# A change to a kernel

A Trainium2 kernel in raw Bass. Each change is traced through the code before it is run; then its result is given, and at the end why.

## The inputs

From the reference program:

~~~python
D_MODEL = 1024
BATCH = 1
SEQ = 512
DEPTH = 1
HEAD_DIM = 64
ROPE_THETA = 10000.0
RMS_EPS = 1e-6
NEG_INF = -1e30
Q_BLOCK = 64
A_HEADS = 8
IDX_HEADS = 8
IDX_DIM = 32
DSA_TOPK_MAX = 256
B_HEADS = 8
B_KV_HEADS = 2
B_GROUP = B_HEADS // B_KV_HEADS
CMP_LEN = 32
CMP_STRIDE = 16
CMP_HIDDEN = 128
SLC_LEN = 64
SLC_TOPN = 16
WINDOW = 512
N_GROUPS = 4
EXPERTS_PER_GROUP = 8
N_EXPERTS = N_GROUPS * EXPERTS_PER_GROUP
TOP_K_INNER = 2
D_EXPERT = 256
MOE_BLOCK = 256
IN_SPLITS = (A_HEADS * HEAD_DIM, HEAD_DIM, HEAD_DIM, IDX_HEADS * IDX_DIM, IDX_DIM, IDX_HEADS,
             B_HEADS * HEAD_DIM, 6 * B_KV_HEADS * HEAD_DIM, 3 * B_HEADS, D_MODEL, D_MODEL)
IN_WIDTH = sum(IN_SPLITS)
SPLIT_POINTS = tuple(int(v) for v in np.cumsum(IN_SPLITS)[:-1])
DEPTH_2 = 2
MIX_WIDTH = D_MODEL
ATT_WIDTH = MIX_WIDTH // 2
FOURIER_WIDTH = MIX_WIDTH - ATT_WIDTH
N_HEADS = 8
HEAD_DIM_2 = ATT_WIDTH // (2 * N_HEADS)
V_HEAD_DIM = 2 * HEAD_DIM_2
N_FGROUPS = 4
Q_BLOCK_2 = 128
def setup_inputs(seed=0):
    out = dict(first_inputs(seed))
    for name, value in second_inputs(seed + 1).items():
        if name != "x":
            out[name + "_2"] = value
    return out
def setup_inputs(seed=0):
    import zlib
    import numpy as np
    out = dict(_drawn_inputs(seed))
    spreads = {}
    factors = {'pe_k': 8.0,
     'b_group': 8.0,
     'b_expert': 8.0,
     'norm_final': 2.699,
     'ln_in_g_2': 5.126,
     'ln_in_b_2': 3.022,
     'subln_g_2': 38.45,
     'b_f_2': 34.529,
     'ln1_g_2': 3.953,
     'ln1_b_2': 3.587,
     'ln2_g_2': 3.871,
     'ln2_b_2': 10.131}
    for name, (base, spread) in spreads.items():
        noise = np.random.default_rng([zlib.crc32(name.encode()), seed]).standard_normal(out[name].shape)
        drawn = base * np.exp(spread * noise) if base else spread * noise
        out[name] = jnp.asarray(drawn.astype(out[name].dtype))
    for name, factor in factors.items():
        out[name] = (out[name] * factor).astype(out[name].dtype)
    return out
~~~

## The kernel

This version passes the check below. Parts that the changes do not touch are left out, as marked.

~~~python
from contextlib import ExitStack
import math
import numpy as np
import concourse.bass as bass
from concourse import mybir
F32 = mybir.dt.float32
F32R = mybir.dt.float32r
I32 = mybir.dt.int32
U32 = mybir.dt.uint32
ALU = mybir.AluOpType
ACT = mybir.ActivationFunctionType
AX = mybir.AxisListType.X
P = 128
# ... lines 14 to 26 left out
RAW = 4
# ... lines 28 to 30 left out
class Memory:
    def __init__(self, nc):
        self.nc, self.n = nc, 0
        self.base = (nc.sbuf_base + 63) // 64 * 64
        self.size = (nc.sbuf_usable_end - self.base) // 32 * 8
        self.pos = 0
    def place(self, dt, *dims):
# ... lines 38 to 43 left out
        assert self.pos <= self.size, (self.pos, self.size)
# ... lines 45 to 47 left out
        elif len(dims) == 3:
# ... lines 49 to 53 left out
    def f(self, *dims):
        return self.place(F32, *dims)
# ... lines 56 to 58 left out
    def __init__(self, e, sem, n=0):
        self.e, self.sem, self.n = e, sem, n
    def wait(self, back=0):
# ... lines 62 to 68 left out
def weight_chunks(io):
    chunks, at, twins = [], {}, {}
# ... lines 71 to 88 left out
            add(f"down{x - 1}", io["w_down"][x - 1], 2, 1, [0], 1024, "(p k) n -> p k n")
    for l in range(2):
        for n, c in enumerate((0, 512, 1024, 256, 768, 1280, 1536, 1792)):
            add(f"mix{l}", io["w_in_2"][l], 8, 4, [c], 256)
        add(f"dft{l}", io["c_dft"], 4, 2, [0], 512)
        wo = io["w_o_2"][l].rearrange("(k p) n -> p k n", p=P)
        at[f"wo{l}"] = len(chunks)
        for c in (0, 512):
            for k in (4, 6, 0, 2):
                chunks.append((wo[:, k:k + 2, c:c + 512], 2, 512))
        at[f"gu{l}"] = len(chunks)
        for f in range(0, 2816, 256):
            add("_", io["w_gu_2"][l], 8, 4, [f], 256)
            add("_", io["w_gu_2"][l], 8, 4, [2816 + f], 256)
# ... lines 103 to 110 stand in the diff
    while i < n:
        cells = PAIRS[(i - first) // 2 % len(PAIRS)] if first <= i < end else SINGLES[i % RAW]
        loads.append((i, cells, max((held[c] for c in cells if c in held), default=None)))
        landed[cells[0]] = landed.get(cells[0], 0) + 1
        for c in cells:
            held[c] = i
            place.append((c, cells[0], 16 * landed[cells[0]]))
            i += 1
    return loads, place, landed
def halves_places(n, apart, whole):
    place, before, last, r = [], [], {}, 0
    for i in range(n):
        if i in whole:
            place.append(None)
# ... lines 125 to 132 left out
def build_program(nc, io):
    with ExitStack() as ctx:
        sems = {}
        goes_on = {
            "ya0": ("x0", 16), "ya1": ("x1", 16), "ya2": ("x2", 16), "ya3": ("x3", 16),
            "ya4": ("gs0", 80), "ya5": ("gs1", 80), "h22": ("gs0", 64), "h23": ("gs1", 64), "ya6": ("gs2", 64), "ya7": ("gs3", 64), "h20": ("gl0", 64), "h21": ("gl1", 64),
            "g2": ("g1", 16), "wf": ("g1", 32), "gF": ("pos", 16), "bf": ("pos", 32), "gL": ("pe", 32), "gO": ("pe", 64),
            "wr": ("w1k", 16), "sg": ("w1k", 48), "br": ("w1v", 16), "c1": ("w1v", 48), "x": ("invf", 16), "gD": ("invf", 32),
            "lp": ("w2", 48), "out": ("x0", 32),
            "m_s": ("at_s", 96), "m_m": ("at_m", 96), "m_x": ("at_x", 96), "m_r": ("at_r", 96), "m_t": ("at_t", 96), "m_h": ("at_h", 96),
            "m_l": ("at_l", 96), "m_pv": ("at_pv", 96), "tr_v": ("at_p", 96), "tr_h1": ("aq_dup", 21), "jb_mm": ("aq_tr", 21),
# ... lines 144 to 155 left out
        for i, (name, _) in enumerate(products):
# ... lines 157 to 159 left out
        met = {}
        def sem(name):
            name = goes_on.get(name, (name,))[0]
            if name not in sems:
                sems[name] = ctx.enter_context(nc.semaphore("s_" + name))
            return sems[name]
        def at(name, n=0):
            return sem(name), goes_on.get(name, (name, 0))[1] + n
        M = Memory(nc)
        ti = M.place(I32, 96)
        bank = [ctx.enter_context(nc.psum_tensor(f"b{i}", [P, 512], F32)) for i in range(8)]
        H2 = nc.dram_tensor("s_h2", [S, D], F32).ap()
        GT = nc.dram_tensor("s_gt", [16, P, S], F32).ap()
        Y2 = nc.dram_tensor("s_y2", [2 * S, D], F32).ap()
        chunks, CH, twins = weight_chunks(io)
# ... lines 175 to 181 stand in the diff
            assert i not in WHOLE
            return i + 1 if i < CH["up0"] else i + 1 - len(WHOLE)
        ident = M.f(P)
        zeros = M.f(256)
        mneg = M.f(4)
        eps = M.f(4)
        raw2 = [M.f(2, 1024) for _ in range(2)]
        raw = [x[:, i, :] for x in raw2 for i in range(2)]
        DUP = [M.f(512) for _ in range(2)]
        ring0 = M.pos
        whi = [M.r(1024) for _ in range(HL)]
        wlo = [M.r(1024) for _ in range(HL)]
        FX = M.pos
        PJ = M.f(4, 2240)
# ... lines 196 to 216 left out
        M.pos = HT1
# ... lines 218 to 231 left out
        M.pos = TM1
# ... lines 233 to 240 left out
        M.pos = AT0
        PTb = [(M.r(4, 512), M.r(4, 512))]
        assert M.pos <= TM1
        M.pos = VE1
# ... lines 245 to 249 left out
        OAB = M.size - 8192 - (M.base + 4 * M.size - LINE_AT) % LINE // 4
        assert M.pos <= OAB
        M.pos = OAB
        OA = (M.r(4, 512), M.r(4, 512))
        OB = (M.r(4, 512), M.r(4, 512))
        M.pos = ring0
        PTb.append((M.r(4, 512), M.r(4, 512)))
        M.pos = FX
# ... lines 258 to 262 left out
        assert M.pos <= OAB
        M.pos = X1E
        late2 = [M.f(2, 1024) for _ in range(4)]
        H2E = M.pos
        late2 = [M.f(2, 1024) for _ in range(3)] + late2
        XN0 = M.pos
        M.pos = X1E
        XTO = [(M.r(8, 128), M.r(8, 128)) for _ in range(2)]
        ATO = (M.r(2, 128), M.r(2, 128))
        M.pos = XN0
        XN2 = [M.f(1024) for _ in range(4)]
        XG, YS = XN2[0:2], XN2[2:4]
# ... lines 275 to 277 left out
        M.pos = HT0
# ... lines 279 to 283 left out
        assert M.pos <= HT0 + 3072
        M.pos = HT0 + 3072
        st2 = M.f(16)
# ... lines 287 to 296 left out
        IOM = M.f(32)
        TKS = M.f(4, 4)
        OE = M.f(16)
        OI = M.f(16, 10)
        IOF = M.f(10)
        OIi = M.f(16, 10).bitcast(I32)
        UTr, ONr, ASr = M.r(128), M.r(128), M.r(4, 32)
        XT = [M.f(8, CAP) for _ in range(2)]
        SG = [M.f(256) for _ in range(2)]
        AT = [M.f(2, CAP) for _ in range(2)]
        assert M.pos <= OAB
        M.line()
        OW0 = M.pos
        OW = [M.f(2, 512) for _ in range(2)]
# ... lines 311 to 323 stand in the diff
        lnb = M.f(64)
        LNT = M.f(4, 2, 8)
        small = M.f(64)
        bdo = M.f(8)
        qsc = M.f(8)
        lamb = M.f(8)
        LPm = M.f(4, 32)
        subg = M.f(4)
        bfc = M.f(8)
        NHhi, NHlo = M.r(8, 512), M.r(8, 512)
        LAY = M.pos
        st3 = small[:, 0:16]
        YA = [M.f(1024) for _ in range(8)]
        scr3 = M.f(1024)
        M.pos = LAY
# ... lines 339 to 355 left out
        M.pos = PT0
        c1, wf = M.f(256), M.f(512)
        M.pos = EE0 + 2048
        C1s, wfR = (M.r(256), M.r(256)), (M.r(512), M.r(512))
        M.pos = EE0
        gO, bO = M.f(1024), M.f(1024)
        M.pos = LAY
# ... lines 363 to 366 left out
        M.pos = UU0
        gD, bD = M.f(1024), M.f(1024)
        assert M.pos <= M.size
        M.pos = XS
# ... lines 371 to 374 left out
        def meet(e):
            met[e] = met.get(e, 0) + 4
            e.drain().then_inc(sem("meet"), 1)
            e.wait_ge(sem("meet"), met[e])
        def view(x, i):
            _, a, b = chunks[i]
            return x[:, 0:a * b].rearrange("p (a b) -> p a b", a=a)
        def flat(x, i):
            return x[:, 0:chunks[i][1] * chunks[i][2]]
        def load_chunks(e, first, end):
            for i, cells, before in LOADS:
                if not first <= i < end:
                    continue
                if before in WHOLE:
# ... lines 389 to 397 stand in the diff
                if len(cells) == 1:
                    e.dma_start(view(raw[cells[0]], i), chunks[i][0]).then_inc(sem(f"w_raw{cells[0]}"), 16)
                else:
                    _, a, b = chunks[i]
                    d = raw2[cells[0] // 2].rearrange("p a b -> p (a b)").rearrange("p (a b) -> p a b", a=2 * a)
                    e.dma_start(d, twins[i]).then_inc(sem(f"w_raw{cells[0]}"), 16)
        halved = {"hi": 0, "lo": 0}
        def hi_to(e, n):
            while halved["hi"] < n:
                i = halved["hi"]
                halved["hi"] += 1
                if i in WHOLE:
                    continue
                cell, of, n_landed = RX[i]
                e.wait_ge(*at(f"w_raw{of}", n_landed))
                if HB[i] is not None:
                    e.wait_ge(*at("w_used", HB[i] + 1))
                e.activation(flat(whi[HX[i]], i), flat(raw[cell], i), ACT.Copy).then_inc(sem("w_hi"), 1)
# ... lines 416 to 426 left out
        def landed_chunk(e, i):
            cell, of, n_landed = RX[i]
            e.wait_ge(*at(f"w_raw{of}", n_landed))
            return view(raw[cell], i)
# ... lines 431 to 434 left out
        def gemm_tail(e, name, units, xhi, xlo, banks, behind):
            w = [chunk(e, i) for i, _ in units]
            for t in range(NT):
                sl = slice(t * P, t * P + P)
                for n, (i, ks) in enumerate(units):
# ... lines 440 to 443 left out
                    if t == 3:
                        m.then_inc(sem("w_used"), 1)
# ... lines 446 to 448 left out
        def gemm_tok(e, name, c0, xhi, xlo, kt, width, banks, free, after=None, tail=0, behind=None):
            for j in range(len(banks)):
                last = tail if j == len(banks) - 1 else 0
                for s in range(kt // 2 - last):
# ... lines 453 to 463 left out
                    m.then_inc(sem("w_used"), 1)
# ... lines 465 to 469 left out
        def tok_done(e, name, c0, kt, j, t):
            if t < 3:
                e.wait_ge(*at("mm_" + name, 3 * j + t + 1))
            else:
                e.wait_ge(*at("w_used", c0 + (j + 1) * (kt // 2)))
        def gemm_feat(e, name, c0, xhi, xlo, kt, bs, free, after=None):
            for s in range(kt // 4):
# ... lines 477 to 486 left out
                m.then_inc(sem("w_used"), 1)
                if after:
                    after(e, s)
        def feat_halves(e, name, c0, xhi, xlo, bs, u, amid):
# ... lines 491 to 502 left out
            m.then_inc(sem("w_used"), 2)
        def turn_pe(e, u, t, src, banks):
            for g in range(2):
                b = banks[2 * (t % 2) + g]
                if t > 1:
                    e.wait_ge(*(at("tr_lo", 8 * u + 2 * (t - 2) + g + 1) if u < 2 else at("tr_v", 8 * (u - 2) + 2 * (t - 2) + g + 1)))
# ... lines 509 to 522 left out
        def gained_act(e, n, t, hi, banks):
            for g in range(2):
# ... lines 525 to 530 left out
                m.then_inc(sem("tr_v"), 1)
            e.wait_ge(*at("tr_v", 8 * n + 2 * t + 1))
            e.activation(hi[:, 0:4, t * P:t * P + P], EV[0].rearrange("p (k n) -> p k n", k=4), ACT.Copy).then_inc(sem("tr_hi"), 1)
        def gained_hi(e, n, t, hi):
            e.wait_ge(*at("tr_v", 8 * n + 2 * t + 2))
# ... lines 536 to 641 left out
        def scalar_norm1(e):
            for t in (0, 2):
                e.dma_start(X[:, t, :], xv[:, t, :]).then_inc(sem(f"x{t}"), 16)
            e.dma_start(g1, io["norm_mix"].partition_broadcast(P)).then_inc(sem("g1"), 16)
# ... lines 646 to 804 left out
        def tensor_compress(e, step):
# ... lines 806 to 817 left out
            elif step % 3 == 1:
# ... lines 819 to 843 left out
        def vector_compress(e, step):
# ... lines 845 to 861 left out
            elif step == 2:
# ... lines 863 to 866 left out
            elif step == 5:
# ... lines 868 to 892 left out
        def scalar_proj(e):
# ... lines 894 to 914 left out
            for u in range(16):
# ... lines 916 to 918 left out
                if u % 2 == 1:
                    for f in range(2):
# ... lines 921 to 923 left out
                        else:
                            e.wait_ge(*at("w_used", c0 + u + 1))
# ... lines 926 to 1123 left out
        def att_free(e, p):
            k, n, _ = preps[p]
            if n >= 3:
                e.wait_ge(*at("at_s", 4 * (kv_last(n - 3) if k == "kv" else q_last(n - 3)) + 4))
# ... lines 1128 to 1155 left out
        def att_pv(e, x):
# ... lines 1157 to 1163 left out
            if kt == 0:
                e.wait_ge(*at("at_l", 4 * b + 4))
# ... lines 1166 to 1178 left out
        def tensor_attention(e):
            for p in range(3):
                att_turn(e, p)
            for i in range(NB + 9):
                if i < NB:
# ... lines 1184 to 1187 left out
                    if i >= 2:
                        e.wait_ge(*at("at_m", i - 1))
# ... lines 1190 to 1192 left out
                    e.matmul(bank[SBK[i % 2]][:, 0:w], q, kl[:, 0:w], start=False, stop=True).then_inc(sem("at_s"), 1)
                k = i - 4
                if 0 <= k < NB:
                    e.wait_ge(*at("at_p", k + 1))
                    if k >= 3:
                        e.wait_ge(*at("at_l", k - 2))
                    for kt in range(k % 4 + 1):
                        m = e.transpose(bank[TBK[k % 3]][:, kt * P:kt * P + P], Ebuf[k % 4][:, kt * P:kt * P + P], ident)
                    m.then_inc(sem("at_t"), 1)
# ... lines 1202 to 1206 left out
        def scalar_attention(e):
# ... lines 1208 to 1210 left out
            for i in range(NB + 9):
                k = i - 5
                if 0 <= k < NB:
                    b, qt = k // 4, k % 4
                    e.wait_ge(*at("at_t", k + 1))
                    if b >= 2:
                        e.wait_ge(*at("at_pv", 4 * (b - 2) + qt + 1))
                    e.activation(PTb[b % 2][0][:, 0:qt + 1, qt * P:qt * P + P],
                                 bank[TBK[k % 3]][:, 0:(qt + 1) * P].rearrange("p (k n) -> p k n", n=P), ACT.Copy).then_inc(sem("at_h"), 1)
                k = i - 1
                if 0 <= k < NB:
                    w, c = (k % 4 + 1) * P, k % 8
                    e.wait_ge(*at("at_m", k + 1))
                    e.activation(Ebuf[k % 4][:, 0:w], Ebuf[k % 4][:, 0:w], ACT.Exp, bias=sm[:, 0, c:c + 1], scale=-1.0,
                                 accum_out=sm[:, 1, c:c + 1]).then_inc(sem("at_x"), 1)
# ... lines 1226 to 1235 left out
        def vector_attention(e):
# ... lines 1237 to 1239 left out
            for i in range(NB + 9):
                k = i - 1
                if 0 <= k < NB:
# ... lines 1243 to 1245 left out
                    e.wait_ge(*at("at_s", k + 1))
                    if k >= 4:
                        e.wait_ge(*at("at_t", k - 3))
                    e.tensor_tensor_reduce(Ebuf[k % 4][:, 0:w], bank[SBK[k % 2]][:, 0:w], m, 1.0, 3e38, ALU.add, ALU.min,
                                           sm[:, 0, c:c + 1]).then_inc(sem("at_m"), 1)
                k = i - 2
                if 0 <= k < NB:
                    c = k % 8
                    e.wait_ge(*at("at_x", k + 1))
                    e.reciprocal(sm[:, 2, c:c + 1], sm[:, 1, c:c + 1]).then_inc(sem("at_r"), 1)
                k = i - 5
                if 0 <= k < NB:
                    b, qt = k // 4, k % 4
                    ph, pl = [x[:, 0:qt + 1, qt * P:qt * P + P] for x in PTb[b % 2]]
                    e.wait_ge(*at("at_h", k + 1))
                    e.tensor_tensor(pl, bank[TBK[k % 3]][:, 0:(qt + 1) * P].rearrange("p (k n) -> p k n", n=P), fr(ph),
                                    ALU.subtract).then_inc(sem("at_l"), 1)
# ... lines 1263 to 1272 left out
        def gpsimd_attention(e):
            for p in range(3):
                att_dup(e, p)
            for i in range(NB + 9):
# ... lines 1277 to 1279 left out
                if 0 <= k < NB:
                    w, c = (k % 4 + 1) * P, k % 8
                    gate = branches[k // 4][7]
                    e.wait_ge(*at("at_r", k + 1))
                    e.tensor_scalar(Ebuf[k % 4][:, 0:w], Ebuf[k % 4][:, 0:w], sm[:, 2, c:c + 1],
                                    1.0 if gate is None else GNS[:, k % 4, gate:gate + 1], ALU.mult, ALU.mult).then_inc(sem("at_p"), 1)
# ... lines 1286 to 1305 left out
        def scalar_merge(e):
# ... lines 1307 to 1321 left out
            e.dma_start(g2, io["norm_ffn"].partition_broadcast(P)).then_inc(sem("g2"), 16)
            e.dma_start(wg, io["w_group"].rearrange("(p k) n -> p k n", p=P)).then_inc(sem("wr"), 16)
            e.dma_start(we, io["w_expert"].rearrange("(p k) n -> p k n", p=P)).then_inc(sem("wr"), 16)
            e.dma_start(br[:, 0:4], io["b_group"].partition_broadcast(P)).then_inc(sem("br"), 16)
            e.dma_start(br[:, 4:36], io["b_expert"].partition_broadcast(P)).then_inc(sem("br"), 16)
            hi_to(e, CH["wout"] + 8)
        def vector_merge(e):
            c0 = CH["branch"]
            for i in range(4):
# ... lines 1331 to 1334 left out
                for f in range(2):
                    k = 2 * i + f
                    c = Chain(e, *at("mg_v", 5 * k))
                    e.wait_ge(*(at("mm_mg", 2 * i + 1) if f == 0 else at("w_used", c0 + 2 * i + 1)))
                    c.inc(e.tensor_tensor(MM[f][:, 0, :], bank[o + f][:, :], g[:, f, :], ALU.mult))
                    e.wait_ge(*(at("mm_mg", 2 * i + 2) if f == 0 else at("w_used", c0 + 2 * i + 2)))
# ... lines 1341 to 1361 left out
        def scalar_square(e, j, t):
# ... lines 1363 to 1365 left out
            e.activation(DUP[t % 2], X1[:, t, 512 * j:512 * j + 512], ACT.Square, scale=1.0 / 32.0, accum_out=st2[:, 12 - 4 * j + t:13 - 4 * j + t]).then_inc(sem("rms_sq"), 1)
# ... lines 1367 to 1376 left out
        def tensor_normed_turn(e, t):
            e.wait_ge(*at("n2_x", 4 + t + 1))
            for g in range(2):
# ... lines 1380 to 1382 left out
                for k in range(4):
                    m = e.transpose(bank[b][:, k * P:k * P + P], XN2[t][:, (4 * g + k) * P:(4 * g + k + 1) * P], ident)
# ... lines 1385 to 1388 left out
            if t == 0:
                e.wait_ge(*at("rt_g", 15))
            for k in range(8):
                m = e.matmul(bank[4][:, 64 * t:64 * t + 36], H2T[t % 2][:, k, :], wr[:, k, :], start=k == 0, stop=k == 7)
            m.then_inc(sem("lg_mm"), 1)
        def gained(e, j, t):
            h = slice(64 * j, 64 * j + 64)
            view = lambda x: x.rearrange("q (p k) -> q p k", k=8)[:, h, :]
            e.wait_ge(*at("mg_x1", 4 * j + t + 1))
            e.tensor_tensor(XN2[t].rearrange("q (k p) -> q p k", k=8)[:, h, :], view(X1[:, t, :]), view(g2), ALU.mult).then_inc(sem("n2_x"), 1)
        def mean_square(e, t):
            e.wait_ge(*at("rms_sq", 8 + t + 1))
            e.scalar_tensor_tensor(out=st2[:, 4 + t:5 + t], in0=st2[:, 12 + t:13 + t], scalar=1e-6, in1=st2[:, 8 + t:9 + t],
                                   op0=ALU.add, op1=ALU.add).then_inc(sem("rms_ms"), 1)
        def normed(e, t):
            e.wait_ge(*at("rms_rs", 4 + t + 1))
            e.wait_ge(*at("tr_pe", 8 + 2 * t + 2))
            e.tensor_scalar(XN2[t], XN2[t], st2[:, t:t + 1], None, ALU.mult).then_inc(sem("n2_xn"), 1)
        def store_normed(e, t):
            e.wait_ge(*at("n2_xn", t + 1))
            e.dma_start(H2[t * P:t * P + P, :], XN2[t]).then_inc(normed_stored(t)[0], 16)
        def scalar_route(e):
            for t in range(NT):
                scalar_square(e, 0, t)
            for t in range(3):
                scalar_square(e, 1, t)
            scalar_normed_turn(e, 0)
            scalar_normed_turn(e, 1)
            scalar_square(e, 1, 3)
            scalar_normed_turn(e, 2)
            store_normed(e, 0)
            store_normed(e, 1)
            scalar_normed_turn(e, 3)
            store_normed(e, 2)
            store_normed(e, 3)
# ... lines 1424 to 1432 stand in the diff
            return x.unsqueeze(2).broadcast_to([P, x.shape[1], n])
        def i3(n, m=4):
            return IO128[:, 0:n].unsqueeze(1).broadcast_to([P, m, n])
        def e4(x):
            return x.rearrange("p t (g i) -> p t g i", g=4)
        def spread(x):
            return x.unsqueeze(2).broadcast_to([P, 4, 4, 8])
        gl, el = LG[:, :, 0:4], LG[:, :, 4:36]
        goh, oh1, oh2, e2, em8, a8 = r3(0, 4), r3(1, 8), r3(2, 8), r3(5, 8), r3(6, 8), r3(12, 8)
        tmp, em, RK = r3(3), r3(4), r3(7)
        OH, RR = RS[:, 8:10, :], RS[:, 14:16, :]
        gx, gidx, gsum, gp, m1, i1, m2, i2, ex, dm, wa, wb = [s4[:, i, :] for i in range(12)]
        slot, col = [s4[:, 12 + 2 * i:14 + 2 * i, :].rearrange("p k t -> p (k t)") for i in range(2)]
        WK = s4[:, 18:20, :]
# ... lines 1447 to 1462 left out
        def vector_route(e):
# ... lines 1464 to 1476 left out
            normed(e, 0)
            normed(e, 1)
# ... lines 1479 to 1482 left out
            normed(e, 2)
# ... lines 1484 to 1490 left out
            for t in range(NT):
                e.wait_ge(*at("rms_rs", 4 + t + 1))
                m = e.scalar_tensor_tensor(out=LG[:, t, :], in0=bank[4][:, 64 * t:64 * t + 36], scalar=st2[:, t:t + 1], in1=br, op0=ALU.mult, op1=ALU.add)
# ... lines 1494 to 1498 left out
            c.wait()
            c.inc(e.tensor_tensor(e4(em), e4(el), goh.unsqueeze(3).broadcast_to([P, 4, 4, 8]), ALU.mult))
            c.wait()
            c.inc(e.tensor_reduce(em8, em.rearrange("p t (g i) -> p t i g", g=4), AX, ALU.add))
            vector_first_of(e, c, em8, 8, m1, i1, oh1, r3(3, 8))
            c.wait()
            c.inc(e.scalar_tensor_tensor(out=e2, in0=oh1, scalar=-3e30, in1=em8, op0=ALU.mult, op1=ALU.add))
            vector_first_of(e, c, e2, 8, m2, i2, oh2, r3(3, 8))
            c.wait()
            c.inc(e.tensor_tensor(a8, oh1, oh2, ALU.add))
            c.wait()
            gs = goh.unsqueeze(3).broadcast_to([P, 4, 4, 8])
            c.inc(e.tensor_tensor(e4(ASr), gs, spread(a8), ALU.mult))
            assert c.n == 20, c.n
# ... lines 1513 to 1519 stand in the diff
            for k in range(2):
                for x in range(2):
                    c.inc(e.tensor_tensor(RH[:, k, x, :].rearrange("p (t n) -> p t n", t=4), OH[:, k, :].rearrange("p (t n) -> p t n", t=4),
                                          bc(TKS[:, 2 * x + k, :], 32), ALU.mult))
            e.wait_ge(*at("rank", 1))
            c.inc(e.tensor_tensor(RR, OH, bank[6][:, 0:128].unsqueeze(1).broadcast_to([P, 2, 128]), ALU.mult))
            c.wait()
            c.inc(e.tensor_reduce(slot, RR.rearrange("p k (t n) -> p (k t) n", t=4), AX, ALU.add))
            c.wait()
            e.tensor_tensor(OHS, i3(CAP, 8), bc(slot, CAP), ALU.is_equal).then_inc(sem("rt_rh"), 1)
            c.inc(e.tensor_copy(RK, bank[6][:, 0:128].rearrange("p (t n) -> p t n", t=4)))
            assert c.n == 31, c.n
            e.wait_ge(*at("rt_exp", 2))
# ... lines 1533 to 1549 left out
        def vector_crowded(e):
# ... lines 1551 to 1568 left out
            assert cur is s_b
# ... lines 1570 to 1636 left out
        def gpsimd_route(e):
# ... lines 1638 to 1640 left out
            c.inc(e.tensor_copy(IO128, IO128.bitcast(I32)))
            c.inc(e.memset(ON, 1.0))
            for x in range(2):
                for k in range(2):
                    c.inc(e.iota(ti[:, 8 + 8 * x + 4 * k:12 + 8 * x + 4 * k], pattern=[[P, 4]], base=x * k * S - NOROW, channel_multiplier=1))
            c.wait()
            c.inc(e.tensor_scalar(IOM, IO128[:, 0:32], 1.0, -1000.0, ALU.mult, ALU.add))
            for x in range(4):
                c.inc(e.tensor_copy(TKS[:, x, :], ti[:, 8 + 4 * x:12 + 4 * x]))
            c.inc(e.affine_select(out=UT, in_=ON, compare_op=ALU.is_gt, fill=0.0, base=0, pattern=[[1, P]], channel_multiplier=-1))
            e.iota(ti[:, 48:56], pattern=[[1, 8]], base=0, channel_multiplier=8).then_inc(sem("rt_io"), 1)
            e.iota(ti[:, 56:58], pattern=[[P, 2]], base=0, channel_multiplier=1).then_inc(sem("rt_io"), 1)
            e.wait_ge(*at("wr", 32))
            c.inc(e.tensor_copy(wr[:, :, 0:4], wg))
# ... lines 1655 to 1660 stand in the diff
        def tensor_route(e):
            tensor_normed_turn(e, 2)
            tensor_logits(e, 2)
            tensor_normed_turn(e, 3)
            tensor_logits(e, 3)
            e.wait_ge(*at("wr_v", 2))
            e.wait_ge(*at("rv", 20))
            e.matmul(bank[6][:, 0:128], UTr, asf, start=True, stop=False, skip_group_check=True)
            for u in (1, 2, 3):
                m = e.matmul(bank[6][:, 32 * u:128], ONr, asf[:, 0:128 - 32 * u], start=False, stop=u == 3, skip_group_check=True)
            m.then_inc(sem("rank"), 1)
            for u in range(NT):
                m = e.matmul(bank[7][:, 0:32], ONr, ASr[:, u, :], start=u == 0, stop=u == 3)
            m.then_inc(sem("rank"), 1)
# ... lines 1675 to 1690 left out
        def tensor_experts(e):
            def tokens(c):
# ... lines 1693 to 1696 left out
                elif c == 1:
# ... lines 1698 to 1701 left out
            def gate_up(c, s):
# ... lines 1703 to 1713 left out
                m.then_inc(sem("w_used"), 1)
# ... lines 1715 to 1724 left out
            def down(c):
# ... lines 1726 to 1729 left out
                elif c == 1:
                    e.wait_ge(*at("table", 2))
                for f in range(2):
# ... lines 1733 to 1736 left out
                    m.then_inc(sem("w_used"), 1)
# ... lines 1738 to 1754 left out
        def scalar_experts(e):
            def tokens(c):
# ... lines 1757 to 1759 left out
                if c >= 2:
                    e.wait_ge(*at("w_used", CH[f"up{c - 2}"] + 4))
                e.activation(XT[i], pv, ACT.Copy).then_inc(sem("mo_th"), 1)
            tokens(0)
            for c in range(NEXP + 1):
                if c > 0:
                    e.wait_ge(*at("mo_at", c))
                    if c >= 3:
                        e.wait_ge(*at("w_used", CH[f"down{c - 3}"] + 2))
                    e.activation(AT[(c - 1) % 2], bank[6][:, 0:2 * CAP].rearrange("p (k n) -> p k n", k=2), ACT.Copy).then_inc(sem("mo_ah"), 1)
                if c < NEXP:
                    i = c % 2
                    e.wait_ge(*at("w_used", CH[f"up{c}"] + 4))
                    if c >= 2:
                        e.wait_ge(*at("mo_at", c - 1))
                    e.activation(SG[i][0:CAP, :].rearrange("t (f p) -> t p f", f=2), bank[i][0:CAP, 0:256].rearrange("t (p f) -> t p f", f=2), ACT.Silu).then_inc(sem("mo_si"), 1)
                if c + 1 < NEXP:
                    tokens(c + 1)
                if c > 0:
                    d, i = c - 1, (c - 1) % 2
                    e.wait_ge(*at("w_used", CH[f"down{d}"] + 2))
                    if d >= 2:
# ... lines 1782 to 1787 stand in the diff
            for c in range(NEXP):
                i = c % 2
                e.wait_ge(*at("mo_si", c + 1))
                e.scalar_tensor_tensor(out=SG[i][0:CAP, :].rearrange("t (f p) -> t f p", f=2), in0=SG[i][0:CAP, :].rearrange("t (f p) -> t f p", f=2),
                                       scalar=TBW[0:CAP, c:c + 1], in1=bank[i][CAP:2 * CAP, 0:256].rearrange("t (p f) -> t f p", f=2),
                                       op0=ALU.mult, op1=ALU.mult).then_inc(sem("mo_ac"), 1)
                if c == 2:
                    vector_crowded(e)
                elif c == 4:
                    vector_block_of(e)
                elif c == 6:
                    vector_crowded_rows(e)
                elif 8 <= c < 13:
                    vector_crowded_rows_of(e, 3 * (c - 8), 3 * (c - 7))
                elif c == 20:
# ... lines 1803 to 1924 left out
        def tensor_final(e):
# ... lines 1926 to 1930 left out
            feat_halves(e, "fh0", CH["mix0"], NHhi, NHlo, (4, 5), 2, lambda f: turn(2 + f))
            meet(e)
        def scalar_final(e):
# ... lines 1934 to 1936 left out
            hi_to(e, CH["mix0"] + HL)
# ... lines 1938 to 1947 left out
            hi_to(e, CH["mix0"] + 1 + HL)
            meet(e)
        def vector_final(e):
            lo_to(e, CH["mix0"] + HL)
            for i in range(13):
# ... lines 1953 to 1958 left out
                if 0 <= i - 4 < 4:
                    t = i - 4
                    e.wait_ge(*at("rms_rs", 8 + t + 1))
                    e.wait_ge(*at("gF", 16))
                    e.scalar_tensor_tensor(out=X1[:, t, :], in0=X1[:, t, :], scalar=st3[:, t:t + 1], in1=gF,
# ... lines 1964 to 1972 left out
            lo_to(e, CH["mix0"] + 1 + HL)
# ... lines 1974 to 2016 left out
        def job_done(e, l, j):
            if j in by_used:
                e.wait_ge(*at("w_used", CH[f"mix{l}"] + by_used[j]))
# ... lines 2020 to 2026 left out
        def bank_free(e, l, j, s):
            if j in ("M3", "B3"):
                job_left(e, l, "D" + str(jbank[j]))
            elif jbank[j] < 4:
                e.wait_ge(*at("m_m", 4 * (NST * l + min(s, NST - 1)) + jbank[j] + 1))
# ... lines 2032 to 2037 left out
        def block_job(e, l, j, halfway):
# ... lines 2039 to 2042 left out
            for tt in range(2 if kind == "V" else 1):
                for s in range(2):
# ... lines 2045 to 2055 left out
                    if not first and s == 0 and (kind != "V" or tt == 1):
                        m.then_inc(sem("w_used"), 1)
            return m
        def tensor_job(e, l, j, s=0, halfway=no_wait):
# ... lines 2060 to 2064 left out
            elif kind == "Y":
# ... lines 2066 to 2069 left out
            elif kind == "C":
# ... lines 2071 to 2075 left out
            elif kind == "D":
# ... lines 2077 to 2082 left out
            elif kind == "M":
# ... lines 2084 to 2090 left out
            if j in by_used:
                m.then_inc(sem("w_used"), 2 if kind == "D" else 1)
            else:
                m.then_inc(sem("jb_mm"), 1)
        def scalar_job(e, l, j):
# ... lines 2096 to 2103 left out
            elif kind == "Q":
                m = e.activation(QT[0][:, n, :], o[:, :], ACT.Copy, scale=qsc[:, n:n + 1])
            elif kind == "K":
                m = e.activation(KT[0][:, n, :], o[:, :], ACT.Copy)
            elif kind == "U":
                e.activation(UC[0][:, n, :], o[:, 0:2], ACT.Copy).then_inc(sem("uc_h"), 1)
                m = e.activation(UU[:, n, :], o[:, :], ACT.Copy)
            elif kind == "C":
# ... lines 2112 to 2117 left out
        def vector_job(e, l, j):
# ... lines 2119 to 2129 left out
            elif kind == "Q":
                m = e.scalar_tensor_tensor(out=QT[1][:, n, :], in0=o[:, :], scalar=qsc[:, n:n + 1], in1=fr(QT[0][:, n, :]), op0=ALU.mult, op1=ALU.subtract)
            elif kind == "K":
                m = e.tensor_tensor(KT[1][:, n, :], o[:, :], fr(KT[0][:, n, :]), ALU.subtract)
            elif kind == "C":
                m = e.tensor_tensor(AB[1][:, n, :], o[:, :], fr(AB[0][:, n, :]), ALU.subtract)
            elif kind == "D":
                m = e.scalar_tensor_tensor(out=CTlo[:, 4 + n, :], in0=o[:, :], scalar=bfc[:, 4 + n:5 + n], in1=fr(CThi[:, 4 + n, :]), op0=ALU.add, op1=ALU.subtract)
            elif kind == "Y":
                e.wait_ge(*at("bf", 16 * (l + 1)))
                m = e.scalar_tensor_tensor(out=bfc[:, 4:8], in0=o[:, 0:8:2], scalar=1.0 / math.sqrt(S), in1=bfc[:, 0:4], op0=ALU.mult, op1=ALU.add)
            elif kind == "M":
# ... lines 2142 to 2157 left out
        def tensor_scores(e, l, s):
# ... lines 2159 to 2164 left out
            if s > 0:
                e.wait_ge(*at("m_m", 4 * (NST * l + s)))
                for j in between(s - 1):
                    job_left(e, l, j)
            for i, (a, b) in enumerate(((0, 0), (0, 1), (1, 0))):
                for j in range(4):
                    r = slice(32 * j, 32 * j + 32)
                    m = e.matmul(bank[j][:, :], QT[a][r, p, qt * P:qt * P + P], KT[b][r, p, :], start=i == 0, stop=i == 2, skip_group_check=True)
                    if i == 2:
                        m.then_inc(sem("m_s"), 1)
        def tensor_turn_p(e, l, k):
            n = NST * l + k
            for hh in range(2):
                e.wait_ge(*at("m_f", 2 * n + hh + 1))
                if k > 0:
                    e.wait_ge(*at("m_l", 2 * (n - 1) + hh + 1))
                elif hh == 0:
# ... lines 2182 to 2184 left out
                m.then_inc(sem("m_t"), 1)
        def tensor_values(e, l, m_):
            p, half = m_ // 2, m_ % 2
            o = bank[6][:, 256 * half:256 * half + 256]
            e.wait_ge(*at("m_l", 2 * (NST * l + 2 * m_ + 2)))
# ... lines 2190 to 2226 left out
        def q0_done(e, l, x):
            if x == 0:
                e.wait_ge(*at(f"mm_fh{l}", 1))
            elif x == 1:
                e.wait_ge(*at("w_used", CH[f"mix{l}"] + 2))
            elif x == 2:
                e.wait_ge(*at(f"mm_k{l}", 1))
            else:
                e.wait_ge(*at("w_used", CH[f"mix{l}"] + 4))
        def scalar_mixer(e, l):
# ... lines 2237 to 2239 left out
            e.dma_start(LPm, io["lam_params_2"][l].partition_broadcast(P)).then_inc(sem("lp"), 16)
# ... lines 2241 to 2260 left out
            for s in range(NST + 3):
# ... lines 2262 to 2268 left out
                if s < NST:
                    for j in range(4):
                        x = EE[s % 2][j]
                        e.wait_ge(*at("m_m", 4 * n + j + 1))
                        e.activation(x, x, ACT.Exp, bias=sm2[:, 0, 4 * s + j:4 * s + j + 1], scale=-1.0,
                                     accum_out=sm2[:, 2, 4 * s + j:4 * s + j + 1]).then_inc(sem("m_x"), 1)
# ... lines 2275 to 2282 left out
        def scalar_turn_p(e, l, k):
            n = NST * l + k
            for hh in range(2):
                e.wait_ge(*at("m_t", 2 * n + hh + 1))
                if k >= 2:
                    e.wait_ge(*at("m_pv", 8 * l + k // 2))
                e.activation(PT2[hh][0][:, :, P * (k % 2):P * (k % 2) + P], bank[4 + hh][:, :].rearrange("p (k n) -> p k n", n=P), ACT.Copy).then_inc(sem("m_h"), 1)
# ... lines 2290 to 2303 left out
        def vector_turn_p(e, l, k):
            n = NST * l + k
            for hh in range(2):
                ph, pl = [x[:, :, P * (k % 2):P * (k % 2) + P] for x in PT2[hh]]
                e.wait_ge(*at("m_h", 2 * n + hh + 1))
                e.tensor_tensor(pl, bank[4 + hh][:, :].rearrange("p (k n) -> p k n", n=P), fr(ph), ALU.subtract).then_inc(sem("m_l"), 1)
        def vector_mixer(e, l):
# ... lines 2311 to 2332 left out
            e.wait_ge(*(at("gL", 32) if l == 0 else at("gD", 32)))
# ... lines 2334 to 2350 left out
            for s in range(NST + 3):
# ... lines 2352 to 2357 left out
                if s < NST:
                    m = TOE[:, 384 - (s % 4) * P:896 - (s % 4) * P]
                    if s >= 2:
                        e.wait_ge(*at("m_t", 2 * (n - 1)))
                    for j in range(4):
                        w, h = 4 * s + j, 2 * (s // 4) + j // 2
                        e.wait_ge(*at("m_s", 4 * n + j + 1))
                        e.tensor_tensor_reduce(EE[s % 2][j], bank[j][:, :], m, 2.0 ** -(h + 1), 3e38, ALU.add, ALU.min, sm2[:, 0, w:w + 1]).then_inc(sem("m_m"), 1)
# ... lines 2366 to 2371 left out
                if s < 4:
                    settle(e, 2 * l, s, *((gL, bL) if l == 0 else (gD, bD)))
# ... lines 2374 to 2381 left out
        def vector_joined(e, l, s, hh):
# ... lines 2383 to 2385 left out
            e.wait_ge(*at("m_x", 4 * n + 2 * hh + 2))
            e.reciprocal(sm2[:, 3, w + 1:w + 2], sm2[:, 2, w + 1:w + 2]).then_inc(sem("m_r"), 1)
            e.wait_ge(*at("m_r", 4 * n + 2 * hh + 1))
            e.tensor_scalar(sm2[:, 3, w:w + 1], sm2[:, 2, w:w + 1], sm2[:, 3, w + 1:w + 2], lamb[:, 5:6], ALU.mult, ALU.mult).then_inc(sem("m_r"), 1)
            e.wait_ge(*at("m_r", 4 * n + 2 * hh + 2))
            e.scalar_tensor_tensor(out=E[2 * hh], in0=E[2 * hh + 1], scalar=sm2[:, 3, w:w + 1], in1=E[2 * hh],
                                   op0=ALU.mult, op1=ALU.add).then_inc(sem("m_f"), 1)
        def gpsimd_mixer(e, l):
            c0 = CH[f"mix{l}"]
            for s in range(NST):
                if 1 <= s <= 12:
# ... lines 2397 to 2399 left out
                    e.wait_ge(*at("m_s", 4 * (NST * l + s) + 1))
# ... lines 2401 to 2424 left out
        def tensor_wo(e, l):
            c0 = CH[f"wo{l}"]
            def wo_chunk(n):
# ... lines 2428 to 2440 left out
                m.then_inc(sem("w_used"), 1)
            e.wait_ge(*at("m_o", 8 * l + 8))
            e.wait_ge(*at("m_l", 2 * NST * (l + 1)))
# ... lines 2444 to 2456 left out
        def scalar_wo(e, l):
# ... lines 2458 to 2461 left out
            e.wait_ge(*at("m_t", 2 * NST * (l + 1)))
            e.dma_start(gO, io["ln1_g_2"][l:l + 1, :].rearrange("a n -> (a n)").partition_broadcast(P)).then_inc(sem("gO"), 16)
            e.dma_start(bO, io["ln1_b_2"][l:l + 1, :].rearrange("a n -> (a n)").partition_broadcast(P)).then_inc(sem("gO"), 16)
# ... lines 2465 to 2514 left out
        def scalar_ffn(e, l):
            e.dma_start(gD, io["ln2_g_2"][l:l + 1, :].rearrange("a n -> (a n)").partition_broadcast(P)).then_inc(sem("gD"), 16)
            e.dma_start(bD, io["ln2_b_2"][l:l + 1, :].rearrange("a n -> (a n)").partition_broadcast(P)).then_inc(sem("gD"), 16)
            for i in range(11):
                o, c0 = 4 * (i % 2), CH[f"gu{l}"] + 4 * i
                hi_to(e, c0 + 1 + HL)
                for f in range(2):
                    n = 22 * l + 2 * i + f
                    if f == 1:
                        e.wait_ge(*at("w_used", c0 + 2))
                    elif i == 0:
# ... lines 2526 to 2543 left out
        def vector_ffn(e, l):
            for i in range(11):
                o, c0 = 4 * (i % 2), CH[f"gu{l}"] + 4 * i
                lo_to(e, c0 + 3 + HL)
                for f in range(2):
                    n = 22 * l + 2 * i + f
                    e.wait_ge(*(at(f"mm_up{l}", i + 1) if f == 0 else at("w_used", c0 + 4)))
# ... lines 2551 to 2658 left out
        def sync_program(e):
            sync_norm1(e)
            load_chunks(e, 0, CH["mix0"] + RAW)
            sync_final(e)
            load_chunks(e, CH["mix0"] + RAW, len(chunks))
# ... lines 2664 to 2669 left out
_INS = ["x", "c_pos", "c_invf", "norm_mix", "w_in", "pe_k", "w1_k", "w2_k", "pe_v", "w1_v", "w2_v", "w_br_a", "w_br_b", "w_out",
        "norm_ffn", "w_group", "b_group", "w_expert", "b_expert", "w_gate_up", "w_down", "norm_final", "ln_in_g_2", "ln_in_b_2",
# ... lines 2672 to 2686 left out
def lay_out(inputs):
# ... lines 2688 to 2697 left out
    lns = [(a["ln_in_g_2"], a["ln_in_b_2"])] + [(a[f"ln{i}_g_2"][l], a[f"ln{i}_b_2"][l]) for l, i in ((0, 1), (0, 2), (1, 1))]
# ... lines 2699 to 2706 left out
    io = {n: nc.dram_tensor("in_" + n, a.shape, mybir.dt.from_np(a.dtype), kind="ExternalInput").ap() for n, a in arrays.items()}
# ... lines 2708 to 2711 left out
~~~

## The check

Each version is built for the chip and then run in the instruction-level simulator with its race detector on. The run must end, and the outputs must be finite and agree with the reference within bounds. A version can fail by a data race, a semaphore race, a deadlock, NaN or inf, wrong values, a read of memory that it has not written, or a refusal by the build. The simulator fills memory that was never written with NaN and refuses most reads of bytes that still belong to an earlier tile.

## Change 1, to the kernel above

~~~diff
--- before.py
+++ after.py
@@ -103,8 +103,8 @@
         add(f"dn{l}", io["w_down_2"][l], 22, 2, (0, 512), 512)
     return chunks, at, twins
 SINGLES = [(0,), (1,), (2,), (3,)]
-TAIL, GATED, RING, MERGED = 4, 10, 16, 22
-PAIRS = [(4, 5), (6, 7), (8, 9), (10, 11), (12, 13), (14, 15), (0, 1), (2, 3), (16, 17), (18, 19), (20, 21), (22, 23), (24, 25), (26, 27), (28, 29)]
+TAIL, GATED, RING, MERGED, GAINS = 4, 10, 16, 22, 30
+PAIRS = [(4, 5), (6, 7), (8, 9), (30, 31), (10, 11), (12, 13), (14, 15), (0, 1), (2, 3), (16, 17), (18, 19), (20, 21), (22, 23), (24, 25), (26, 27), (28, 29)]
 def raw_places(n, first, end):
     loads, place, held, landed = [], [], {}, {}
     i = 0
@@ -175,7 +175,7 @@
         WHOLE = range(CH["up0"], CH["mix0"])
         LOADS, RX, landed = raw_places(len(chunks), CH["up0"], CH["mix0"])
         HX, HB = halves_places(len(chunks), (CH["gu0"], CH["mix1"], CH["gu1"]), WHOLE)
-        for cell, a, m in ((20, "at_s", "m_s"), (22, "at_m", "m_m"), (24, "at_x", "m_x"), (26, "at_r", "m_r"), (18, "at_t", "m_t"), (16, "at_h", "m_h"), (28, "at_l", "m_l")):
+        for cell, a, m in ((20, "at_s", "m_s"), (22, "at_m", "m_m"), (24, "at_x", "m_x"), (26, "at_r", "m_r"), (18, "at_t", "m_t"), (16, "at_h", "m_h"), (28, "at_l", "m_l"), (30, "at_p", "tr_v")):
             goes_on[f"w_raw{cell}"] = (a, 96)
             goes_on[m] = (a, 96 + 16 * landed[cell])
         def halved_by(i):
@@ -311,13 +311,13 @@
         OWR = [(M.r(2, 512), M.r(2, 512)) for _ in range(2)]
         M.pos = OW0
         raw2 += [M.f(2, 1024) for _ in range(3)] + late2[0:3]
-        top = OW0 + 6144
+        gains = M.f(2, 1024)
+        assert M.pos <= M.size
         M.pos = ring0
-        raw2 += [M.f(2, 1024) for _ in range(3)] + late2[3:7]
+        raw2 += [M.f(2, 1024) for _ in range(3)] + late2[3:7] + [gains]
         assert M.pos <= FX
         raw += [x[:, i, :] for x in raw2[2:] for i in range(2)]
         M.pos = M.size - 3072
-        assert top <= M.pos, (top, M.pos)
         gF, gL, bL = M.f(1024), M.f(1024), M.f(1024)
         M.pos = X1E
         TOE = M.f(896)
@@ -389,9 +389,9 @@
                     e.wait_ge(*at("w_used", before + 1))
                 elif before is not None:
                     e.wait_ge(*at("w_lo", halved_by(before)))
-                elif cells[0] >= RING:
+                elif RING <= cells[0] < GAINS:
                     e.wait_ge(*at("w_used", CH["up0"]))
-                elif cells[0] >= GATED:
+                elif GATED <= cells[0] < RING:
                     e.wait_ge(*at("mg_v", 40))
                 elif cells[0] >= TAIL:
                     e.wait_ge(*at("w_used", CH["wout"]))
@@ -1424,9 +1424,6 @@
             e.wait_ge(*at("rv", 22))
             e.activation(r3(11, 4), r3(10, 4), ACT.Exp).then_inc(sem("rt_exp"), 1)
             e.activation(ex, dm, ACT.Exp).then_inc(sem("rt_exp"), 1)
-            e.dma_start(gF, io["norm_final"].partition_broadcast(P)).then_inc(sem("gF"), 16)
-            e.dma_start(gL, io["ln_in_g_2"].partition_broadcast(P)).then_inc(sem("gL"), 16)
-            e.dma_start(bL, io["ln_in_b_2"].partition_broadcast(P)).then_inc(sem("gL"), 16)
         def r3(i, n=32):
             return RS[:, i, 0:4 * n].rearrange("p (t n) -> p t n", t=4)
         def bc(x, n):
@@ -1513,7 +1510,6 @@
             c.inc(e.tensor_tensor(dm, m2, m1, ALU.subtract))
             c.inc(e.tensor_tensor(r3(10, 4), gl, bc(gx, 4), ALU.subtract))
             assert c.n == 22, c.n
-            normed(e, 3)
             for k, x in enumerate((oh1, oh2)):
                 c.inc(e.tensor_tensor(e4(OH[:, k, :].rearrange("p (t n) -> p t n", t=4)), gs, spread(x), ALU.mult))
             c.wait()
@@ -1655,6 +1651,7 @@
             c.inc(e.tensor_copy(wr[:, :, 4:36], we))
             for t in range(NT):
                 rms_root(e, 1, t, st2)
+            normed(e, 3)
             for t, x in enumerate(XG):
                 e.wait_ge(*normed_stored(t))
                 e.memset(x, 0.0).then_inc(sem("xgz"), 1)
@@ -1782,6 +1779,10 @@
                         e.wait_ge(*at(f"ys{i}", 16 * (d // 2)))
                     for h in range(2):
                         e.activation(YS[i][0:CAP, 512 * h:512 * h + 512], bank[2 + i][CAP * h:CAP * h + CAP, :], ACT.Copy).then_inc(sem("mo_y"), 1)
+            e.wait_ge(*at("w_used", CH["mix0"]))
+            e.dma_start(gF, io["norm_final"].partition_broadcast(P)).then_inc(sem("gF"), 16)
+            e.dma_start(gL, io["ln_in_g_2"].partition_broadcast(P)).then_inc(sem("gL"), 16)
+            e.dma_start(bL, io["ln_in_b_2"].partition_broadcast(P)).then_inc(sem("gL"), 16)
             meet(e)
         def vector_experts(e):
             e.wait_ge(*at("table", 2))
~~~

### Trace

1. Hunks in order.
 - `PAIRS` gains `(30, 31)` as its fourth entry, and `GAINS = 30` is new.
 - `goes_on` puts `w_raw30` on semaphore `at_p` at 96, and `tr_v` after it.
 - `gains = M.f(2, 1024)` is placed after six kilowords at `OW0`, and appended last to `raw2`. The `top` assert goes.
 - The first-load gates in `load_chunks` become ranges.
 - The `gF`, `gL`, `bL` loads leave `scalar_route` and move to the end of `scalar_experts`, behind `w_used` at `CH["mix0"]`.
 - `normed(e, 3)` leaves `vector_route` and enters `gpsimd_route` after the four `rms_root` calls. It touches `XN2[3]`, `st2`, `rms_rs`, `tr_pe`, `n2_xn`.

2. Does index 15 of `raw2` name `gains`? The list has 2 pairs (cells 0–3), 3 at `OW0` (4–9), 3 late (10–15), 3 at `ring0` (16–21), 4 late (22–29), then `gains`. That is 15 entries before it, and `raw2[30 // 2]` is `gains`. `late2` holds 3 + 4 = 7, so `[3:7]` is four entries. The flat `raw` list skips the first two pairs and gives cells 30 and 31.

3. Does `gains` fit? The passing code asserted `OW0 + 6144 <= M.size - 3072`, so `OW0 + 8192 <= M.size - 1024`. The new assert holds with at least 1024 words to spare. It overlaps `gF` and perhaps `gL`, which matters for the moved loads.

4. When may cell 30 first be written? Its `before` is None. `RING <= 30 < GAINS` is false, `GATED <= 30 < RING` is false, so `cells[0] >= TAIL` applies: `w_used` at `CH["wout"]`. The bytes lie in the `OA`/`OB` range or its tail pad. The branch matmuls are the last users of those outputs, and cells 4–9 beside it carry the same gate because all branch chunks are used by then. The old occupant, `gF`, no longer loads in this phase. The other layouts printed with an end assert stop at or below `OAB`. No conflict is shown.

5. Ring rotation: pair number q uses `PAIRS[q % 16]`. Pair 0 uses (4,5), pair 3 uses (30,31), pair 4 (10,11) waits on `mg_v` 40, pair 7 is (0,1), and pair 19 returns to (30,31) and waits for `w_used` at the chunk of pair 3 plus one. Each refill looks back 16 pairs, so the consumer is never asked for a chunk still behind it in the sync queue. No cycle arises.

6. Semaphore `at_p`: attention raises it to 96. Cell 30's loads raise it by 16 each, `landed[30]` times, and `tr_v` starts at `96 + 16 * landed[30]`. `at` reads `goes_on` at call time, so the old entry is replaced before engine code runs. The users of `tr_v` printed here have `u >= 2`, in the final turn and later. The second norm's turn uses `8 + 2 * t` of `tr_pe`, so it has `u = 1` and is not on `tr_v`. Expert chunks have all been used before `meet`, so the last load of cell 30 has landed.

7. Gain vectors: `w_used` at `CH["mix0"]` means every expert chunk was read, the one in `gains` included. Scalar already waits at `CH[f"down{d}"] + 2` for the last expert. `OW` and `OWR` end at `OW0 + 6144`, which the old assert kept below `gF`. The reader in `vector_final` waits for `gF` 16, and layer 0 waits for `gL` 32. The load order on Scalar is unchanged.

8. `normed(e, 3)` on Pool: both tensors and the scalar are in SBUF, so the rule that GpSimd cannot reach PSUM is respected. Waits are `rms_rs` 8 and `tr_pe` 8 + 6 + 2 = 16. Transposes of turn 3 read `XN2[3]` before that count. Pool blocks here until turn 3, and tensor needs `rt_g` 15 from Pool only earlier, at t = 0. The later `xgz` memsets come after stores 0 and 1, which do not need Pool. No deadlock is printed.

9. Who raises `n2_xn` now? Vector raises it for t = 0, 1, 2, and Pool for t = 3. `store_normed` waits for `n2_xn` at `t + 1`, a running count. With one engine, 3 meant that tiles 0, 1, 2 were done. With two, can the count be 3 from tiles 0, 1 and 3? The Trainium skill's overview of the chip says the engines have their own instruction streams and are ordered only through semaphores. So something must order Vector's `normed(e, 2)` before Pool's `normed(e, 3)`.

10. Candidates. `tr_pe` 16 comes from Tensor after `tensor_logits(e, 2)` and turn 3. That needs `n2_x` 8 from `gained`, and freed banks and `H2T` copies. An evacuation of turn 2 by Vector would precede its `normed(2)`, and so does not show that multiply done. `rms_rs` 8 is Pool's own root, fed by `mean_square(e, 3)`. The place of that call lies in lines left out. If it stands after `normed(e, 2)`, Vector's in-order queue closes the case. Scalar does `scalar_square(e, 1, 3)` before its turn 2, so an earlier place is natural.

11. Without that order: Vector has done tiles 0 and 1 (count 2), Tensor ends turn 3, and Pool raises the count to 3. Scalar has passed `scalar_normed_turn(e, 3)`, and `store_normed(e, 2)` passes its wait at 3 while `XN2[2]` is still unnormalised or being multiplied. The wait for 3 can be met by different increments. Tile 3's own wait at 4 needs all four, so it is sound.

12. Removed waits on Vector: `tr_pe` 16 and `rms_rs` 8. Its logits loop already waits `rms_rs` 8, and the values in `bank[4]` follow turn 3. Nothing else is exposed.

13. Weighing: space, ring, gates and gain loads close. The weak place is `n2_xn`, counted by two engines but waited on as if one engine counted in tile order. No printed line orders tile 2's increment before tile 3's; a hidden placement such as that of `mean_square(e, 3)` could. The forecast is a semaphore race at `store_normed(e, 2)`, with the data race on `XN2[2]` as its consequence.

Verdict before the run: it fails with a semaphore race (chance of passing: 36 in 100).

### Result

The version failed with a semaphore race.

~~~text
SemaphoreRace: Pool (I-1344) increments semaphore 154:s_n2_xn from 3 to 4 and is not ordered after Activation (I-15905)'s wait for it >= 3, which can be met by DVE (I-20080) (incremented it to 3) and also by this update: on hardware the wait may pass after either.
~~~

## Trying a fix

Step 9 found it and step 11 gives its course. Pool (I-1344) is `normed(e, 3)`, DVE (I-20080) is Vector's `normed(e, 2)`, and Activation (I-15905) waits for `s_n2_xn` at 3 in `store_normed(e, 2)`. Pool must wait for Vector's three increments.

~~~diff
--- before.py
+++ after.py
@@ -1652,4 +1652,5 @@
             for t in range(NT):
                 rms_root(e, 1, t, st2)
+            e.wait_ge(*at("n2_xn", 3))
             normed(e, 3)
             for t, x in enumerate(XG):
~~~

Pool's increment now comes after the three that the store waits at 1 to 3 count, so none of those waits can be met by it. Vector's `normed(e, 2)` needs only `rms_rs` 7 and `tr_pe` 14; all four roots precede the new wait on Pool, so no printed cycle arises. No count or address changes. The remaining risk is a second fault that the first hid, such as the shared `at_p` semaphore or the reuse of `gF`'s bytes. Chance of passing: 85 in 100.

The patched version passed the check.

The run confirms that the wait before `normed(e, 3)` cures the reported race and that no deadlock follows; the patched version was not run on a chip. It orders more than needed, giving up the overlap of tile 3's multiply with Vector's tile 2, and holding Pool's later work too. "Pool must wait for Vector's three increments" is too strong: a semaphore of its own for tile 3 would also do. No run tested each hunk alone.

## Why change 1 failed

For a wait for at least a count of equal increments, as here, an uncounted increment is safe only when it is ordered after the wait or after the increments that the wait counted; the message tests for this order. The Trainium skill's overview of the chip agrees that engines are ordered only through semaphores. Before the change all four increments came from Vector's one queue, so 3 meant tiles 0 to 2.

A chip could be harmed: on the other order the DMA to `H2` reads `XN2[2]` before or during its normalising multiply (not run).

The trace in hindsight. Steps 9 and 11 decided it, and they hold. Step 10 rested on the left-out place of `mean_square(e, 3)`; the result settles that no order came from it. Step 4, on the old users of the bytes of `gains`, and step 8, on a cycle through Pool, rested partly on left-out lines; the pass of the patched version supports step 4 for the simulator, and step 8 even with one more wait on Pool. One clause of step 8 is false: stores 0 and 1 do need Pool, because `normed(e, 0)` and `normed(e, 1)` wait for `rms_rs` 5 and 6, which Pool's `rms_root` calls raise. It does no harm, since those calls stand ahead of `normed(e, 3)` in Pool's queue. Step 4 also says too much of the end asserts: the layout of `gD` and `bD` is held only to `M.size`, not to `OAB`; their printed loads come later, in `scalar_ffn`. That `gains` overlaps `gF`, in step 3, depends on the value of `OW0`, which the printed lines do not fix.

To carry over. When one of several equal increments of a running count moves to another engine, check every wait below the final total: each increment that the wait does not count must be ordered behind those that it counts, or behind the wait itself. Where neither order holds, add one, or give the moved increment its own semaphore.
